# A change to a kernel

A Trainium2 kernel in Tile. Each change is traced through the code before it is run; then its result is given, and at the end why.

## The inputs

From the reference program:

~~~python
D_MODEL = 1024
BATCH = 1
SEQ = 1024
DEPTH = 1
MEM_TOKENS = 256
EPS = 1e-6
GLA_HEADS = 4
GLA_DK = 64
GLA_DV = 128
GLA_GATE_RANK = 16
GLA_GATE_NORM = 16.0
GLA_CHUNK = 64
MLA_HEADS = 8
MLA_Q_RANK = 256
MLA_KV_RANK = 128
MLA_NOPE = 64
MLA_ROPE = 32
MLA_QK = MLA_NOPE + MLA_ROPE
MLA_V = 64
ROPE_THETA = 10000.0
Q_BLOCK = 128
XA_HEADS = 4
XA_HEAD_DIM = 128
D_FF = 2816
CONV_W = 3
GLA_QK_W = GLA_HEADS * GLA_DK
GLA_V_W = GLA_HEADS * GLA_DV
MLA_OUT_W = MLA_HEADS * MLA_V
MIX_WIDTH = GLA_V_W + MLA_OUT_W
IN_SPLITS = (GLA_QK_W, GLA_QK_W, GLA_V_W, GLA_GATE_RANK, GLA_V_W, MLA_Q_RANK, MLA_KV_RANK, MLA_ROPE)
IN_WIDTH = int(sum(IN_SPLITS))
IN_SPLIT_POINTS = tuple(int(p) for p in np.cumsum(IN_SPLITS)[:-1])
kernel_name = "hymba_gla_mla_memxattn_convffn"
~~~

The reference program's inputs, by name, type and shape:

~~~text
x: float32 [1, 1024, 1024]
mem: float32 [1, 256, 1024]
positions: int32 [1, 1024]
norm_mix: float32 [1, 1024]
w_in: float32 [1, 1024, 1968]
gla_gate_w2: float32 [1, 16, 256]
gla_gate_b: float32 [1, 256]
gla_out_norm: float32 [1, 128]
mla_q_a_norm: float32 [1, 256]
mla_w_uq: float32 [1, 256, 768]
mla_kv_a_norm: float32 [1, 128]
mla_w_ukv: float32 [1, 128, 1024]
mla_q_norm: float32 [1, 96]
mla_k_norm: float32 [1, 96]
w_out: float32 [1, 1024, 1024]
norm_xa: float32 [1, 1024]
norm_mem: float32 [1, 1024]
xa_w_q: float32 [1, 1024, 512]
xa_w_kv: float32 [1, 1024, 1024]
xa_q_norm: float32 [1, 128]
xa_k_norm: float32 [1, 128]
xa_w_o: float32 [1, 512, 1024]
norm_ffn: float32 [1, 1024]
ffn_w_gate: float32 [1, 1024, 2816]
ffn_w_up: float32 [1, 1024, 2816]
ffn_conv_w: float32 [1, 3, 2816]
ffn_conv_b: float32 [1, 2816]
ffn_w_down: float32 [1, 2816, 1024]
~~~

## The kernel

This version passes the check below. Parts that the changes do not touch are left out, as marked.

~~~python
from contextlib import ExitStack
import numpy as np
import concourse.bacc as bacc
import concourse.bass as bass
import concourse.tile as tile
from concourse import mybir
from concourse.bass_utils import run_bass_kernel_spmd
from concourse.masks import make_identity
F32 = mybir.dt.float32
F32R = mybir.dt.float32r
BF16 = mybir.dt.bfloat16
I32 = mybir.dt.int32
# ... lines 13 to 15 left out
AX = mybir.AxisListType
P = 128
S = 1024
D = 1024
NB = S // P
KD = D // P
EPS = 1e-6
GH, GDK, GDV, GRANK = 4, 64, 128, 16
MH, MQR, MKVR, NOPE, ROPE, MQK, MV = 8, 256, 128, 64, 32, 96, 64
XH, XD, MEM = 4, 128, 256
F = 2816
NF = F // P
C_Q, C_K, C_V, C_A, C_OG, C_CQ, C_CKV, C_PE, C_END = 0, 256, 512, 1024, 1040, 1552, 1808, 1936, 1968
NEG = -1.0e30
def build(tc, a, out, dbg=None):
    nc = tc.nc
    dbg = dbg or (lambda *_: None)
    es = ExitStack()
    PSUM = bass.MemoryType.PSUM
    const = es.enter_context(tc.tile_pool(name="const", bufs=1))
    big = es.enter_context(tc.tile_pool(name="big", bufs=8))
    def psum(name):
        return tc.tile_pool(name=name, bufs=1, space=PSUM, reuse_waits="tile")
    def pool(name, side=None):
        return tc.tile_pool(name=name, bufs=1, reuse_waits="tile", **({"side": side} if side else {}))
    def k16(shape, dt, name):
        return big.tile(shape, dt, name=name, tag="k16", bufs=8)
    mm = nc.tensor.matmul
    def act(o, i, f, **kw):
        nc.scalar.activation(out=o, in_=i, func=f, **kw)
    def tt(o, x, y, op, eng=None):
        (eng or nc.vector).tensor_tensor(out=o, in0=x, in1=y, op=op)
    def stt(o, x, s, y, op0, op1):
        nc.vector.scalar_tensor_tensor(out=o, in0=x, scalar=s, in1=y, op0=op0, op1=op1)
    def f32(ap):
        return ap.bitcast(F32)
    def split(hi, lo, src, gain=None):
        if gain is None:
            act(hi, src, AF.Copy)
            tt(lo, src, f32(hi), ALU.subtract)
        else:
            act(hi, src, AF.Copy, scale=gain)
            stt(lo, src, gain, f32(hi), ALU.mult, ALU.subtract)
    def mm3(o, pairs, last=True):
        n = len(pairs)
        for i, (lh, ll, rh, rl) in enumerate(pairs):
            mm(o, lhsT=ll, rhs=rh, start=i == 0, stop=False)
            mm(o, lhsT=lh, rhs=rl, start=False, stop=False)
            mm(o, lhsT=lh, rhs=rh, start=False, stop=last and i == n - 1)
    ident = const.tile([P, P], F32, name="ident")
    make_identity(nc, ident)
    identb = const.tile([P, P], BF16, name="identb")
    nc.vector.tensor_copy(out=identb, in_=ident)
    maskb = const.tile([P, P], BF16, name="maskb")
    nc.gpsimd.memset(maskb, 0.0)
    nc.gpsimd.affine_select(out=maskb, in_=maskb, pattern=[[-1, P]], compare_op=ALU.is_ge,
                            fill=NEG, base=0, channel_multiplier=1)
    mask8 = const.tile([P, P], mybir.dt.int8, name="mask8")
    nc.gpsimd.memset(mask8, 1.0)
    nc.gpsimd.affine_select(out=mask8, in_=mask8, pattern=[[1, P]], compare_op=ALU.is_ge,
                            fill=0.0, base=0, channel_multiplier=-1)
    umat = const.tile([P, P], F32, name="umat")
# ... lines 78 to 81 left out
    R_CW, R_CB, R_XQ, R_XK, R_MQ, R_MK, R_NM, R_NX, R_MEM = 0, 66, 88, 89, 90, 91, 92, 100, 108
    cols = const.tile([P, P], F32, name="cols")
    def rows_load():
        rows = p1c.tile([P, P], F32, name="rows")
        nc.vector.memset(rows, 0.0)
        ld = nc.scalar.dma_start
        ld(out=rows[R_NM:R_NM + 8, :], in_=a["norm_mix"].rearrange("o (r c) -> (o r) c", c=P))
        ld(out=rows[R_CW:R_CW + 66, :], in_=a["ffn_conv_w"].rearrange("o w (r c) -> (o w r) c", c=P))
        ld(out=rows[R_CB:R_CB + 22, :], in_=a["ffn_conv_b"].rearrange("o (r c) -> (o r) c", c=P))
        ld(out=rows[R_XQ:R_XQ + 1, :], in_=a["xa_q_norm"])
        ld(out=rows[R_XK:R_XK + 1, :], in_=a["xa_k_norm"])
        ld(out=rows[R_MQ:R_MQ + 1, 0:NOPE], in_=a["mla_q_norm"][:, 0:NOPE])
# ... lines 94 to 100 stand in the diff
    def col(r):
        return cols[:, r:r + 1]
    alr = const.tile([P, NB, GRANK + 1], F32, name="alr")
    sspe = const.tile([P, NB], F32, name="sspe")
    xsrow = const.tile([P, NB, XH], F32, name="xsrow")
    nc.vector.memset(alr[:, :, GRANK:GRANK + 1], 1.0)
    smp = es.enter_context(tc.tile_pool(name="smp", bufs=1))
    def small(shape, name, bufs=3):
        return smp.tile(shape, F32, name=name, tag=name, bufs=bufs)
    def rsqrt(dst, ssq, n, inv, post=None, nm="rs"):
        ms = small([P, 8], nm + "_m", 2)[:, 0:n]
        nc.vector.tensor_scalar(out=ms, in0=ssq, scalar1=inv, scalar2=EPS, op0=ALU.mult, op1=ALU.add)
# ... lines 113 to 115 left out
        nc.vector.tensor_scalar(out=yi, in0=yi, scalar1=-1, scalar2=0x5F3759DF, op0=ALU.mult, op1=ALU.add)
        tq = small([P, 8], nm + "_t", 2)[:, 0:n]
        for i in range(3):
            tt(tq, yy, yy, ALU.mult)
            stt(tq, tq, -0.5, ms, ALU.mult, ALU.mult)
            stt(dst if (i == 2 and post is None) else yy, tq, 1.5, yy, ALU.add, ALU.mult)
        if post is not None:
            nc.vector.tensor_scalar(out=dst, in0=yy, scalar1=post, scalar2=None, op0=ALU.mult)
    epsc = const.tile([P, 1], F32, name="epsc")
    nc.vector.memset(epsc, EPS)
    def rsqrt_act(dst, ssq, n, inv, post=None, nm="ra"):
        yy = small([P, 8], nm + "_y", 2)[:, 0:n]
        act(yy, ssq, AF.Ln, scale=inv, bias=epsc)
        act(yy, yy, AF.Exp, scale=-0.5)
        ms = small([P, 8], nm + "_m", 2)[:, 0:n]
        nc.vector.tensor_scalar(out=ms, in0=ssq, scalar1=inv, scalar2=EPS, op0=ALU.mult, op1=ALU.add)
        tq = small([P, 8], nm + "_t", 2)[:, 0:n]
        tt(tq, yy, yy, ALU.mult)
        stt(tq, tq, -0.5, ms, ALU.mult, ALU.mult)
        stt(yy if post else dst, tq, 1.5, yy, ALU.add, ALU.mult)
        if post is not None:
            nc.vector.tensor_scalar(out=dst, in0=yy, scalar1=post, scalar2=None, op0=ALU.mult)
    def load_piece(pl, dram, r0, c0, n, name, gain=None, kts=2, rb=2, wb=10):
        raw = pl.tile([P, kts, n], F32, name=f"raw_{name}", tag="raw", bufs=rb)
        nc.sync.dma_start(out=raw, in_=dram[r0:r0 + kts * P, c0:c0 + n].rearrange("(k p) n -> p k n", p=P))
        hi = pl.tile([P, kts, n], F32R, name=f"hi_{name}", tag="w", bufs=wb)
        lo = pl.tile([P, kts, n], F32R, name=f"lo_{name}", tag="w", bufs=wb)
        if gain is None:
            split(hi, lo, raw)
        else:
            for j in range(kts):
                split(hi[:, j], lo[:, j], raw[:, j], col(gain + r0 // P + j))
        return hi, lo
    def load_chunk(pl, dram, c0, n, nk, name, gain=None):
        ps = [load_piece(pl, dram, 2 * P * i, c0, n, f"{name}{i}", gain) for i in range(nk // 2)]
        return [(ps[k // 2][0][:, k % 2], ps[k // 2][1][:, k % 2]) for k in range(nk)]
    def transpose_block(srcs, hi, lo, tp):
        for k, s_ in enumerate(srcs):
            nc.tensor.transpose(tp[:, k, :], s_, ident)
        split(hi, lo, tp)
    def xblk(lst, t):
        return lst[t // 4][:, :, (t % 4) * P:(t % 4 + 1) * P]
    def norm_transpose(src, hi, lo, pl, tp, gain=None, tag="hn", nb=2):
        xn = pl.tile([P, D], F32, name="xn", tag=tag, bufs=nb)
        ss = small([P, 1], "nss")
        act(xn, src, AF.Square, accum_out=ss)
        r = small([P, 1], "nr")
        rsqrt_act(r, ss, 1, 1.0 / D)
        if gain is None:
            nc.vector.tensor_scalar(out=xn, in0=src, scalar1=r, scalar2=None, op0=ALU.mult)
# ... lines 166 to 197 stand in the diff
        r = small([P, 1], "nr")
# ... lines 199 to 209 stand in the diff
    rt1 = p1c.tile([P, 6, NB, 16], F32, name="rt1", tag="raw", bufs=2)
    ktab = p1c.tile([P, 4, NB, 16], F32, name="ktab")
    ang, kq, kh, sn, cs, rtmp = [rt1[:, i] for i in range(6)]
    posi = const.tile([P, NB], I32, name="posi")
    nc.scalar.dma_start(out=posi, in_=a["positions"].rearrange("o (t p) -> p (o t)", p=P))
    posf = const.tile([P, NB], F32, name="posf")
    nc.vector.tensor_copy(out=posf, in_=posi)
    inv = const.tile([P, 16], F32, name="inv")
# ... lines 218 to 220 left out
    tt(ang, posf.unsqueeze(2).broadcast_to(shp), inv.unsqueeze(1).broadcast_to(shp), ALU.mult)
    MAGIC = 12582912.0
    nc.vector.tensor_scalar(out=kq, in0=ang, scalar1=float(np.float32(1 / (2 * np.pi))), scalar2=MAGIC,
                            op0=ALU.mult, op1=ALU.add)
    nc.vector.tensor_scalar(out=kq, in0=kq, scalar1=MAGIC, scalar2=None, op0=ALU.subtract)
    nc.vector.tensor_scalar(out=kh, in0=kq, scalar1=MAGIC * 2048, scalar2=None, op0=ALU.add)
# ... lines 227 to 229 left out
    for i in range(4):
        q = 2.0 ** (np.floor(np.log2(rem)) - 11)
        v = np.floor(rem / q) * q if i < 3 else float(np.float32(rem))
        pieces.append(float(v))
        rem -= v
    for i, c in enumerate(pieces):
        stt(ang, kh, -c, ang, ALU.mult, ALU.add)
        stt(ang, kq, -c, ang, ALU.mult, ALU.add)
    PI = float(np.nextafter(np.float32(np.pi), np.float32(0)))
    nc.vector.tensor_scalar(out=ang, in0=ang, scalar1=PI, scalar2=-PI, op0=ALU.min, op1=ALU.max)
    act(sn, ang, AF.Sin)
    act(ang, ang, AF.Abs)
    nc.vector.tensor_scalar(out=ang, in0=ang, scalar1=-1.0, scalar2=float(np.float32(np.pi / 2)),
# ... lines 243 to 271 stand in the diff
        for m_ in range(2):
            for hf in range(2):
                o = pj(512)
                mm3(o, [(W[k][0][:, m_ * P:(m_ + 1) * P], W[k][1][:, m_ * P:(m_ + 1) * P], xh[hf][:, k], xl[hf][:, k])
# ... lines 276 to 281 stand in the diff
    nc.sync.dma_start(out=w2[GRANK:GRANK + 1, :], in_=a["gla_gate_b"])
    qbd = g.tile([P, 2, 2, 2, P], F32, name="qbd")
    attb = [g.tile([P, GH, P], F32, name=f"attb{i}") for i in range(1)]
    st = [g.tile([P, 2, 256], F32, name=f"st{i}") for i in range(2)]
    for z in [qbd] + attb + st:
        nc.gpsimd.memset(z, 0.0)
    def gla(pr):
        tok = slice(pr * 256, (pr + 1) * 256)
        def gt(name, shape=[P, 2, 256], bufs=1):
            return g.tile(shape, F32, name=name, tag=name, bufs=bufs)
        ap_ = gl([GRANK + 1, 2, P], "alrp")
        for b in range(2):
# ... lines 294 to 299 stand in the diff
        la = gt("la")
        act(la, z, AF.Abs)
# ... lines 302 to 307 stand in the diff
                mm(cp[:, hp, b * P:(b + 1) * P], lhsT=la[:, b, hp * P:(hp + 1) * P], rhs=umat, start=True, stop=True)
        cum, e1, e2, e3 = gt("cum"), gt("e1"), gt("e2"), gt("e3")
        nc.vector.tensor_copy(out=cum, in_=cp)
        act(e1, cp, AF.Exp)
        act(e2, cp, AF.Exp, scale=-1.0)
        cv = cum.rearrange("p h (c i) -> p (h c) i", i=64)
        tt(e3.rearrange("p h (c i) -> p (h c) i", i=64), cv[:, :, 63:64].broadcast_to([P, 8, 64]), cv, ALU.subtract)
        act(e3, e3, AF.Exp)
        dec = small([P, 2, 2, 2], "dec", 2)
        nc.vector.tensor_copy(out=dec, in_=e1.rearrange("p h (b c i) -> p h b c i", c=2, i=64)[:, :, :, :, 63])
        d128 = small([P, 2, 2, 1], "d128", 2)
        tt(d128, dec[:, :, :, 0:1], dec[:, :, :, 1:2], ALU.mult)
        e1v = e1.rearrange("p h (b i) -> p h b i", b=2)
        for par in range(2):
            r = slice(64 * par, 64 * par + 64)
            tt(qbd[r, :, :, par], e1v[r], qkT[r, 0:2, tok].rearrange("p h (b i) -> p h b i", b=2), ALU.mult)
        tt(e1, e1, qkT[:, 0:2, tok], ALU.mult)
        tt(e2, e2, qkT[:, 2:4, tok], ALU.mult)
        tt(e3, e3, qkT[:, 2:4, tok], ALU.mult)
        tt(e1v[:, :, :, 64:128], e1v[:, :, :, 64:128], dec[:, :, :, 0:1].broadcast_to([P, 2, 2, 64]), ALU.mult)
        ke2 = cum.rearrange("p h (b i) -> p h b i", b=2)
        e3v = e3.rearrange("p h (b i) -> p h b i", b=2)
# ... lines 330 to 335 stand in the diff
            at = gl([P, GH, P], "att")
            for hp in range(2):
                mm(at[:, 2 * hp:2 * hp + 2], lhsT=e2v[:, hp, b], rhs=qbd[:, hp, b], start=True, stop=True)
# ... lines 339 to 361 stand in the diff
                       start=True, stop=True)
                for par in range(2):
                    r = slice(64 * par, 64 * par + 64)
                    c = slice(128 * par, 128 * par + 128)
                    for hp in range(2):
                        if t == 0:
# ... lines 368 to 373 stand in the diff
            nc.vector.tensor_reduce(out=ss, in_=osq, axis=AX.X, op=ALU.add)
            r = small([P, GH], "gr", 2)
# ... lines 376 to 387 stand in the diff
        nc.vector.tensor_reduce(out=ss[:, 0:1], in_=sq[:, 0:256], axis=AX.X, op=ALU.add)
        nc.vector.tensor_reduce(out=ss[:, 1:2], in_=sq[:, 256:384], axis=AX.X, op=ALU.add)
        nc.vector.tensor_reduce(out=sspe[:, t:t + 1], in_=sq[:, 384:416], axis=AX.X, op=ALU.add)
        nc.vector.tensor_scalar(out=ss[:, 1:2], in0=ss[:, 1:2], scalar1=2.0, scalar2=None, op0=ALU.mult)
        r = small([P, 2], "cr")
        rsqrt(r, ss, 2, 1.0 / MQR)
        act(kpe[:, t], o[:, 384:416], AF.Copy)
        stt(ctm[:, t, 0:256], o[:, 0:256], r[:, 0:1], cgain[:, 0:256], ALU.mult, ALU.mult)
        stt(ctm[:, t, 256:384], o[:, 256:384], r[:, 1:2], cgain[:, 256:384], ALU.mult, ALU.mult)
        rtm = small([P, 16], "rtm", 2)
        tt(krot[:, t, 0:16], kpe[:, t, 0:16], ktab[:, 0, t], ALU.mult)
        tt(rtm, kpe[:, t, 16:32], ktab[:, 1, t], ALU.mult)
        tt(krot[:, t, 0:16], krot[:, t, 0:16], rtm, ALU.subtract)
        tt(krot[:, t, 16:32], kpe[:, t, 16:32], ktab[:, 2, t], ALU.mult)
# ... lines 402 to 452 stand in the diff
        nc.vector.tensor_reduce(out=ss[:, 4:8], in_=sq[:, :, 0:NOPE], axis=AX.X, op=ALU.add)
        nc.vector.tensor_scalar(out=ss[:, 4:8], in0=ss[:, 4:8], scalar1=sspe[:, t:t + 1], scalar2=None, op0=ALU.add)
        sq = m.tile([P, 4, MQK], F32, name="msq", tag="msq", bufs=1)
        tt(sq, qn, qn, ALU.mult, nc.gpsimd)
# ... lines 457 to 463 stand in the diff
        tt(kn[:, :, NOPE:], krot[:, t].unsqueeze(1).broadcast_to([P, 4, ROPE]), rk.broadcast_to([P, 4, ROPE]), ALU.mult)
        rt = m.tile([P, 2, 4, 16], F32, name="rt", tag="rt", bufs=1)
        x1, x2 = qn[:, :, 64:80], qn[:, :, 80:96]
        def tb(i):
            return tab[:, i, t].unsqueeze(1).broadcast_to([P, 4, 16])
        pe_ = nc.gpsimd
        tt(rt[:, 0], x2, tb(1), ALU.mult, pe_)
        tt(rt[:, 1], x1, tb(3), ALU.mult, pe_)
        tt(x1, x1, tb(0), ALU.mult, pe_)
# ... lines 473 to 536 stand in the diff
        KTl = k16([MQK, 4, S], F32R, f"KTl{gi}")
# ... lines 538 to 566 stand in the diff
    qps = psum("qps"); qpc = qps.__enter__()
    def tp3():
        return qpc.tile([P, KD, P], F32, name="tp", tag="tp", bufs=2)
    def pj3(shape=[P, 512], name="pj", bufs=3):
        return qpc.tile(shape, F32, name=name, tag=name, bufs=bufs)
    oh, ol, hh = [], [], []
    for hf in range(2):
        oh.append(k16([P, KD, 512], F32R, f"oh{hf}"))
        ol.append(k16([P, KD, 512], F32R, f"ol{hf}"))
        for t in range(4 * hf, 4 * hf + 4):
            srcs = [og[:, t, k * P:(k + 1) * P] for k in range(4)]
            srcs += [VO[i][:, t, k * P:(k + 1) * P] for i in range(2) for k in range(2)]
            transpose_block(srcs, xblk(oh, t), xblk(ol, t), tp3())
    for hf in range(2):
        hh.append(k16([P, 4, D], F32, f"hh{hf}"))
        nc.sync.dma_start(out=hh[hf], in_=a["x"][hf * 512:(hf + 1) * 512, :].rearrange("(t p) n -> p t n", p=P))
    h_ = [hh[t // 4][:, t % 4] for t in range(NB)]
    for n in range(2):
        W = load_chunk(p3c, a["w_out"], n * 512, 512, KD, f"wo{n}")
        for t in range(NB):
            o = pj3()
            mm3(o, [(xblk(oh, t)[:, k], xblk(ol, t)[:, k], W[k][0], W[k][1]) for k in range(KD)])
            hs = h_[t][:, n * 512:(n + 1) * 512]
            tt(hs, hs, o, ALU.add)
# ... lines 591 to 593 left out
    def hn_half(hf):
        hnh[hf] = k16([P, KD, 512], F32R, f"hnh{hf}")
        hnl[hf] = k16([P, KD, 512], F32R, f"hnl{hf}")
        for t in range(4 * hf, 4 * hf + 4):
            norm_transpose(h_[t], xblk(hnh, t), xblk(hnl, t), p3c, tp3())
    def heads_norm(o, post, dst):
        xs = p3c.tile([P, XH, XD], F32, name="xs", tag="xs", bufs=2)
        act(xs, o.rearrange("p (h d) -> p h d", h=XH), AF.Copy)
        xsq = p3c.tile([P, XH, XD], F32, name="xsq", tag="xsq", bufs=1)
        act(xsq, xs, AF.Square)
        ss = small([P, XH], "xss", 2)
        nc.vector.tensor_reduce(out=ss, in_=xsq, axis=AX.X, op=ALU.add)
        rsqrt_act(dst, ss, XH, 1.0 / XD, post=post)
        return xs
    hn_half(0)
    xk16 = k16([P, 2, XH, MEM], F32R, "xk16")
    mn = k16([P, 2, KD, MEM], F32R, "mn")
# ... lines 611 to 614 left out
    for n in range(2):
        W = load_chunk(p3c, a["xa_w_kv"], n * 512, 512, KD, f"xkv{n}", R_MEM)
        for b in range(2):
            bs = slice(b * P, (b + 1) * P)
            o = pj3()
            mm3(o, [(mn[:, 0, k, bs], mn[:, 1, k, bs], W[k][0], W[k][1]) for k in range(KD)])
            if n == 1:
                nc.vector.tensor_copy(out=xv[:, b], in_=o)
                continue
            r = small([P, XH], "xr", 2)
            xs = heads_norm(o, None, r)
            tt(xs, xs, r.unsqueeze(2).broadcast_to([P, XH, XD]), ALU.mult)
            tp = pj3([P, XH, P], "xt", 1)
            for h in range(XH):
                nc.tensor.transpose(tp[:, h], xs[:, h], ident)
            split(xk16[:, 0, :, bs], xk16[:, 1, :, bs], tp, col(R_XK))
    QX = []
    W = load_chunk(p3c, a["xa_w_q"], 0, 512, KD, "xq", R_NX)
    for hf in range(2):
        if hf:
            hn_half(1)
        qx = k16([P, 2, XH, 512], F32R, f"qx{hf}")
        QX.append(qx)
        for t in range(4 * hf, 4 * hf + 4):
            ts_ = slice((t % 4) * P, (t % 4 + 1) * P)
            o = pj3()
            mm3(o, [(xblk(hnh, t)[:, k], xblk(hnl, t)[:, k], W[k][0], W[k][1]) for k in range(KD)])
            xs = heads_norm(o, float(XD ** -0.5), xsrow[:, t])
            tp = pj3([P, XH, P], "xt", 1)
            for h in range(XH):
                nc.tensor.transpose(tp[:, h], xs[:, h], ident)
            split(qx[:, 0, :, ts_], qx[:, 1, :, ts_], tp, col(R_XQ))
    qps.__exit__(None, None, None)
    p3.__exit__(None, None, None)
    p4 = pool("p4"); p4c = p4.__enter__()
    aps = psum("aps"); apc = aps.__enter__()
    def pa(shape, name, tag, bufs):
        return apc.tile(shape, F32, name=name, tag=tag, bufs=bufs)
# ... lines 653 to 657 left out
    def xa_scores(t):
        hf, ts_ = t // 4, slice((t % 4) * P, (t % 4 + 1) * P)
        s_ = pa([P, XH, MEM], "XS", "XS", 1)
        for h in range(XH):
            mm3(s_[:, h], [(QX[hf][:, 0, h, ts_], QX[hf][:, 1, h, ts_], xk16[:, 0, h], xk16[:, 1, h])])
        mx = small([P, XH], "xmx", 2)
        nc.vector.tensor_reduce(out=mx, in_=s_, axis=AX.X, op=ALU.max, negate=True)
        tt(mx, mx, xsrow[:, t], ALU.mult)
        p = p4c.tile([P, XH, MEM], F32, name="xp", tag="xp", bufs=2)
        rs = small([P, XH], "xrs", 2)
        for h in range(XH):
            act(p[:, h], s_[:, h], AF.Exp, scale=xsrow[:, t, h:h + 1], bias=mx[:, h:h + 1], accum_out=rs[:, h:h + 1])
        ri = small([P, XH], "xri", 2)
        nc.vector.reciprocal(out=ri, in_=rs)
        tt(p, p, ri.unsqueeze(2).broadcast_to([P, XH, MEM]), ALU.mult)
        return p
    def xa_out(t, p):
        hf = t // 4
        op_ = pa([P, XH, P], "XO", "XO", 1)
        for hh_ in range(2):
            tp = pa([P, 2, 2, P], "XPT", "XPT", 1)
            for h in range(2):
                for b in range(2):
                    nc.tensor.transpose(tp[:, h, b], p[:, 2 * hh_ + h, b * P:(b + 1) * P], ident)
            pT = p4c.tile([P, 2, 2, P], F32, name="xpT", tag="xpT", bufs=2)
            if hh_:
                act(pT, tp, AF.Copy)
            else:
                nc.vector.tensor_copy(out=pT, in_=tp)
            for h in range(2):
                h4 = 2 * hh_ + h
                for b in range(2):
                    mm(op_[:, h4], lhsT=xv[:, b, h4 * XD:(h4 + 1) * XD], rhs=pT[:, h, b], start=b == 0, stop=b == 1)
        oT = p4c.tile([P, 2, XH, P], F32R, name="xoT", tag="xoT", bufs=1)
        split(oT[:, 0], oT[:, 1], op_)
        for n in range(2):
            o = pa([P, 512], "xo", "xo", 2)
            mm3(o, [(oT[:, 0, k], oT[:, 1, k], WO[n][k // 2][0][:, k % 2], WO[n][k // 2][1][:, k % 2])
                    for k in range(XH)])
            hs = h_[t][:, n * 512:(n + 1) * 512]
            tt(hs, hs, o, ALU.add)
        if t % 4 == 0:
            fh.append(k16([P, KD, 512], F32R, f"fh{hf}"))
            fl.append(k16([P, KD, 512], F32R, f"fl{hf}"))
        norm_transpose(h_[t], xblk(fh, t), xblk(fl, t), p4c, pa([P, KD, P], "ftp", "ftp", 1), gain=fgain, tag="fn", nb=1)
    p_ = xa_scores(0)
    for t in range(NB):
        p_n = xa_scores(t + 1) if t < NB - 1 else None
# ... lines 706 to 709 left out
    aps.__exit__(None, None, None)
    p4.__exit__(None, None, None)
    xvp.__exit__(None, None, None)
    fp = pool("ffn"); fc = fp.__enter__()
    fps = psum("fps"); fpc = fps.__enter__()
    def fw(dram, f, name):
        raw = fc.tile([P, KD, P], F32, name=f"r{name}", tag="raw", bufs=3)
        nc.sync.dma_start(out=raw, in_=dram[:, f * P:(f + 1) * P].rearrange("(k p) n -> p k n", p=P))
        hi = fc.tile([P, KD, P], F32R, name=f"h{name}", tag="gw", bufs=6)
        lo = fc.tile([P, KD, P], F32R, name=f"l{name}", tag="gw", bufs=6)
        split(hi, lo, raw)
        return hi, lo
    FB = 2
    gbuf = [None]
    def gate_up(f):
# ... lines 725 to 740 left out
        gh, gl = gbuf[0][:, f % FB, 0], gbuf[0][:, f % FB, 1]
        split(gh, gl, c)
        return gh, gl
    def down_w(f):
        raw = fc.tile([P, D], F32, name="rd", tag="raw", bufs=3)
# ... lines 746 to 785 left out
    for name, shape in _INS.items():
# ... lines 787 to 794 left out
~~~

## The check

Each version is built for the chip and then run in the instruction-level simulator with its race detector on. The run must end, and the outputs must be finite and agree with the reference within bounds. A version can fail by a data race, a semaphore race, a deadlock, NaN or inf, wrong values, a read of memory that it has not written, or a refusal by the build. The simulator fills memory that was never written with NaN and refuses most reads of bytes that still belong to an earlier tile. Tile gives a tile its slot at its first write; tiles of one tag take their slots in the order in which the code first writes them, while other ready work may be reordered; a deadlock over slots is found when the kernel is built.

## Change 1, to the kernel above

~~~diff
--- before.py
+++ after.py
@@ -94,7 +94,7 @@
         ld(out=rows[R_MK:R_MK + 1, 0:NOPE], in_=a["mla_k_norm"][:, 0:NOPE])
         ld(out=rows[R_NX:R_NX + 8, :], in_=a["norm_xa"].rearrange("o (r c) -> (o r) c", c=P))
         ld(out=rows[R_MEM:R_MEM + 8, :], in_=a["norm_mem"].rearrange("o (r c) -> (o r) c", c=P))
-        cps = gl([P, P], "cps")
+        cps = pj(P, name="cps")
         nc.tensor.transpose(cps, rows, ident)
         nc.vector.tensor_copy(out=cols, in_=cps)
         nc.vector.memset(cols[64:96, R_MQ:R_MQ + 2], 1.0)
@@ -166,32 +166,46 @@
         else:
             stt(xn, src, r, gain, ALU.mult, ALU.mult)
         transpose_block([xn[:, k * P:(k + 1) * P] for k in range(KD)], hi, lo, tp)
-    glps = psum("glps"); gps = glps.__enter__()
-    def gl(shape, name):
-        return gps.tile(shape, F32, name=name, tag="gl", bufs=1)
+    sched = tc.manual_schedule(engines={mybir.EngineType.PE})
+    sched.__enter__()
+    active = []
+    def bg(n=1, width=2):
+        for _ in range(n):
+            if not active:
+                return
+            gen = active.pop(0)
+            try:
+                next(gen)
+            except StopIteration:
+                continue
+            active.insert(min(width - 1, len(active)), gen)
+    def drain():
+        while active:
+            bg()
+    psx = psum("psx"); pxc = psx.__enter__()
+    def pj(n=512, shape=None, name="pj"):
+        t_ = pxc.tile(shape or [P, 512], F32, name=name, tag="pj", bufs=3)
+        return t_ if shape else t_[:, 0:n]
+    yx = psum("yx"); yxc = yx.__enter__()
+    def tp1():
+        return yxc.tile([P, KD, P], F32, name="tp", tag="tp", bufs=2)
     p1 = pool("p1"); p1c = p1.__enter__()
-    pp = psum("p1ps"); ppc = pp.__enter__()
     xp = pool("xp", "right"); xpc = xp.__enter__()
     xh = [k16([P, KD, 512], F32R, f"xh{i}") for i in range(2)]
     xl = [k16([P, KD, 512], F32R, f"xl{i}") for i in range(2)]
-    def bcast(pl, name, o, src):
+    def bcast(o, src):
         nc.scalar.dma_start(out=o, in_=src.partition_broadcast(P).rearrange("p o n -> p (o n)"))
         return o
     cgain = p1c.tile([P, 384], F32, name="cgain")
     ogain = p1c.tile([P, GDV], F32, name="ogain")
     kpe = p1c.tile([P, NB, ROPE], F32, name="kpe")
-    def pj(n, name="pj"):
-        return ppc.tile([P, 512], F32, name=name, tag="pj", bufs=3)[:, 0:n]
-    def tp1():
-        return ppc.tile([P, KD, P], F32, name="tp", tag="tp", bufs=2)
-    for t in range(NB):
+    xbs = []
+    def xload(t):
         xb = xpc.tile([P, D], F32, name="xb", tag="xb", bufs=3)
         nc.sync.dma_start(out=xb, in_=a["x"][t * P:(t + 1) * P, :])
-        if t == 0:
-            rows_load()
-            bcast(p1c, "cg", cgain[:, 0:256], a["mla_q_a_norm"])
-            bcast(p1c, "cg", cgain[:, 256:384], a["mla_kv_a_norm"])
-            bcast(p1c, "og", ogain, a["gla_out_norm"])
+        xbs.append(xb)
+    def xnorm(t):
+        xb = xbs[t]
         ss = small([P, 1], "nss")
         tp = tp1()
         act(tp.rearrange("p k i -> p (k i)"), xb, AF.Square, accum_out=ss)
@@ -199,11 +213,43 @@
         rsqrt(r, ss, 1, 1.0 / D)
         nc.vector.tensor_scalar(out=xb, in0=xb, scalar1=r, scalar2=None, op0=ALU.mult)
         transpose_block([xb[:, k * P:(k + 1) * P] for k in range(KD)], xblk(xh, t), xblk(xl, t), tp)
+    xload(0)
+    rows_load()
+    bcast(cgain[:, 0:256], a["mla_q_a_norm"])
+    bcast(cgain[:, 256:384], a["mla_kv_a_norm"])
+    bcast(ogain, a["gla_out_norm"])
+    def chunk(c0, n, name, consume, pre=None):
+        W = load_chunk(p1c, a["w_in"], c0, n, KD, name, R_NM)
+        for t in range(NB):
+            if pre:
+                pre(t)
+            o = pj(n)
+            for k in range(KD):
+                x_h, x_l = xblk(xh, t)[:, k], xblk(xl, t)[:, k]
+                mm(o, lhsT=x_l, rhs=W[k][0], start=k == 0, stop=False)
+                mm(o, lhsT=x_h, rhs=W[k][1], start=False, stop=False)
+                mm(o, lhsT=x_h, rhs=W[k][0], start=False, stop=k == KD - 1)
+                if k % 2:
+                    bg()
+            consume(o, t)
+    og = k16([P, NB, 512], F32, "og")
+    def use_og1(o, t):
+        act(alr[:, t, 0:GRANK], o[:, 0:GRANK], AF.Copy)
+        act(og[:, t, 0:256], o[:, GRANK:272], AF.Silu)
+    def use_og2(o, t):
+        act(og[:, t, 256:512], o, AF.Silu)
+        tt(og[:, t].rearrange("p (h v) -> p h v", h=GH), og[:, t].rearrange("p (h v) -> p h v", h=GH),
+           ogain.unsqueeze(1).broadcast_to([P, GH, GDV]), ALU.mult, nc.gpsimd)
+    def pre0(t):
+        if t == 0:
+            xnorm(0)
+        if t + 1 < NB:
+            xload(t + 1)
+            xnorm(t + 1)
+    chunk(C_A, 272, "wa", use_og1, pre0)
     xp.__exit__(None, None, None)
-    def proj(W, n, t):
-        o = pj(n)
-        mm3(o, [(xblk(xh, t)[:, k], xblk(xl, t)[:, k], W[k][0], W[k][1]) for k in range(KD)])
-        return o
+    yx.__exit__(None, None, None)
+    chunk(C_A + 272, 256, "wg", use_og2)
     tab = const.tile([P, 4, NB, 16], F32, name="tab")
     krot = const.tile([P, NB, ROPE], F32, name="krot")
     shp = [P, NB, 16]
@@ -243,29 +289,13 @@
                             op0=ALU.mult, op1=ALU.add)
     act(cs, ang, AF.Sin)
     rg = const.tile([P, 2, ROPE], F32, name="rg")
-    bcast(const, "rg", rg[:, 0], a["mla_q_norm"][:, NOPE:])
-    bcast(const, "rg", rg[:, 1], a["mla_k_norm"][:, NOPE:])
+    bcast(rg[:, 0], a["mla_q_norm"][:, NOPE:])
+    bcast(rg[:, 1], a["mla_k_norm"][:, NOPE:])
     for j, o in ((0, tab), (1, ktab)):
         g1 = rg[:, j, 0:16].unsqueeze(1).broadcast_to(shp)
         g2 = rg[:, j, 16:32].unsqueeze(1).broadcast_to(shp)
         for i, (x, g_) in enumerate(((cs, g1), (sn, g2), (cs, g2), (sn, g1))):
             tt(o[:, i], x, g_, ALU.mult)
-    og = k16([P, NB, 512], F32, "og")
-    vt = k16([P, NB, 512], F32, "vt")
-    c0 = C_V
-    for ci, n in enumerate((348, 346, 346)):
-        W = load_chunk(p1c, a["w_in"], c0, n, KD, f"wv{ci}", R_NM)
-        for t in range(NB):
-            o = proj(W, n, t)
-            for lo_, hi_, dst, kind in ((C_V, C_A, vt, 0), (C_A, C_OG, alr, 0), (C_OG, C_CQ, og, 1)):
-                x0, x1 = max(lo_, c0), min(hi_, c0 + n)
-                if x0 < x1:
-                    (act(dst[:, t, x0 - lo_:x1 - lo_], o[:, x0 - c0:x1 - c0], AF.Silu) if kind else
-                     nc.vector.tensor_copy(out=dst[:, t, x0 - lo_:x1 - lo_], in_=o[:, x0 - c0:x1 - c0]))
-            if ci == 2:
-                tt(og[:, t].rearrange("p (h v) -> p h v", h=GH), og[:, t].rearrange("p (h v) -> p h v", h=GH),
-                   ogain.unsqueeze(1).broadcast_to([P, GH, GDV]), ALU.mult, nc.gpsimd)
-        c0 += n
     qkT = k16([P, 4, S], F32, "qkT")
     for mh in range(2):
         W = load_chunk(p1c, a["w_in"], C_Q + 256 * mh, 256, KD, f"wq{mh}", R_NM)
@@ -276,6 +306,10 @@
                         for k in range(KD)])
                 act(qkT[:, 2 * mh + m_, hf * 512:(hf + 1) * 512], o, AF.Copy, scale=(GDK ** -0.5 if mh == 0 else 1.0))
     tc.keep_in_program_order(nc.scalar.preload_act_table_set("natural_log_exp_and_others"))
+    vt = k16([P, NB, 512], F32, "vt")
+    gps = psum("gps"); gpc = gps.__enter__()
+    def gl(shape, name):
+        return gpc.tile(shape, F32, name=name, tag="gl", bufs=5)
     glp = pool("gla", "right"); g = glp.__enter__()
     w2 = g.tile([GRANK + 1, 256], F32, name="w2")
     nc.sync.dma_start(out=w2[0:GRANK, :], in_=a["gla_gate_w2"])
@@ -294,6 +328,7 @@
             nc.tensor.transpose(ap_[:, b], alr[:, 2 * pr + b, :], ident)
         alT = gt("alT", [GRANK + 1, 2, P])
         nc.vector.tensor_copy(out=alT, in_=ap_)
+        yield
         z = gl([P, 2, 256], "z")
         for b in range(2):
             mm(z[:, b], lhsT=alT[:, b], rhs=w2, start=True, stop=True)
@@ -302,6 +337,8 @@
         act(la, la, AF.Exp, scale=-1.0)
         act(la, la, AF.Ln, bias=1.0)
         stt(la, z, 0.0, la, ALU.min, ALU.subtract)
+        yield
+        yield
         cp = gl([P, 2, 256], "cum")
         for hp in range(2):
             for b in range(2):
@@ -330,6 +367,10 @@
         e2v = e2.rearrange("p h (b i) -> p h b i", b=2)
         tt(ke2[:, :, :, 0:64], e3v[:, :, :, 0:64], dec[:, :, :, 1:2].broadcast_to([P, 2, 2, 64]), ALU.mult)
         nc.gpsimd.tensor_copy(out=ke2[:, :, :, 64:128], in_=e3v[:, :, :, 64:128])
+        yield
+        yield
+        yield
+        yield
         for b in range(2):
             t = 2 * pr + b
             s_old, s_new = st[t % 2], st[(t + 1) % 2]
@@ -339,23 +380,16 @@
             for hp in range(2):
                 mm(at[0:64, 2 * hp:2 * hp + 2, 64:128], lhsT=e3v[:, hp, b, 0:64], rhs=qbd[:, hp, b, :, 64:128],
                    start=True, stop=True)
-            ab = attb[0]
-            nc.vector.copy_predicated(out=ab, mask=mask8.unsqueeze(1).broadcast_to([P, GH, P]), data=at)
-            o = gl([P, GH, GDV], "go")
-            for h in range(GH):
-                hp = h // 2
-                if t and h % 2 == 0:
-                    mm(o[:, h:h + 2].rearrange("p h v -> p (h v)"), lhsT=e1v[:, hp, b], rhs=s_old[:, hp, :],
-                       start=True, stop=False)
-                mm(o[:, h], lhsT=ab[:, h], rhs=vt[:, t, h * P:(h + 1) * P], start=t == 0, stop=(t == 0) or h % 2 == 1)
-            osb = gt("osb", [P, GH, GDV])
-            act(osb, o, AF.Copy)
             if t < NB - 1:
                 kt = gl([P, 256], "ket")
                 for hp in range(2):
                     nc.tensor.transpose(kt[:, hp * P:(hp + 1) * P], ke2[:, hp, b], ident)
                 ktm = gt("ktm", [P, 256])
                 act(ktm, kt, AF.Copy)
+            ab = attb[0]
+            nc.vector.copy_predicated(out=ab, mask=mask8.unsqueeze(1).broadcast_to([P, GH, P]), data=at)
+            yield
+            if t < NB - 1:
                 ds = gl([P, 2, 256], "dS")
                 for hp in range(2):
                     mm(ds[:, hp], lhsT=ktm[:, hp * P:(hp + 1) * P], rhs=vt[:, t, hp * 256:(hp + 1) * 256],
@@ -368,6 +402,16 @@
                             nc.vector.tensor_copy(out=s_new[r, hp, c], in_=ds[r, hp, c])
                         else:
                             stt(s_new[r, hp, c], s_old[r, hp, c], d128[r, hp, b], ds[r, hp, c], ALU.mult, ALU.add)
+                yield
+            o = gl([P, GH, GDV], "go")
+            for h in range(GH):
+                hp = h // 2
+                if t and h % 2 == 0:
+                    mm(o[:, h:h + 2].rearrange("p h v -> p (h v)"), lhsT=e1v[:, hp, b], rhs=s_old[:, hp, :],
+                       start=True, stop=False)
+                mm(o[:, h], lhsT=ab[:, h], rhs=vt[:, t, h * P:(h + 1) * P], start=t == 0, stop=(t == 0) or h % 2 == 1)
+            osb = gt("osb", [P, GH, GDV])
+            act(osb, o, AF.Copy)
             osq = la.rearrange("p b (h v) -> p (b h) v", v=GDV)
             act(osq, osb, AF.Square)
             ss = small([P, GH], "gss", 2)
@@ -376,12 +420,19 @@
             rsqrt_act(r, ss, GH, 1.0 / GDV, nm="rg")
             tt(osb, osb, r.unsqueeze(2).broadcast_to([P, GH, GDV]), ALU.mult)
             tt(og[:, t], og[:, t], osb.rearrange("p h v -> p (h v)"), ALU.mult)
-    for i in range(4):
-        gla(i)
+            yield
+    def gla_all():
+        for i in range(4):
+            yield from gla(i)
+    active.append(gla_all())
+    def use_v(j):
+        def f(o, t):
+            nc.vector.tensor_copy(out=vt[:, t, 256 * j:256 * (j + 1)], in_=o)
+        return f
+    chunk(C_V, 256, "wv0", use_v(0))
+    chunk(C_V + 256, 256, "wv1", use_v(1))
     ctm = k16([P, NB, 384], F32, "ctm")
-    W = load_chunk(p1c, a["w_in"], C_CQ, 416, KD, "wc", R_NM)
-    for t in range(NB):
-        o = proj(W, 416, t)
+    def use_c(o, t):
         sq = p1c.tile([P, 416], F32, name="csq", tag="csq", bufs=1)
         act(sq, o, AF.Square)
         ss = small([P, 2], "css")
@@ -402,51 +453,48 @@
         rtm = small([P, 16], "rtm", 2)
         tt(rtm, kpe[:, t, 0:16], ktab[:, 3, t], ALU.mult)
         tt(krot[:, t, 16:32], krot[:, t, 16:32], rtm, ALU.add)
-    pp.__exit__(None, None, None)
+    chunk(C_CQ, 416, "wc", use_c)
     p1.__exit__(None, None, None)
-    mlp = pool("mla"); m = mlp.__enter__()
-    mps = psum("mps"); mpc = mps.__enter__()
+    ppl = pool("prep"); m = ppl.__enter__()
     AH = 2
-    NPB = 4
-    prn = [0, 0]
-    def pr_(shape, name):
-        prn[0] += 1
-        if prn[1] and prn[0] % 2:
-            return gl(shape, name)
-        return mpc.tile(shape, F32, name=name, tag="pr", bufs=1)
     def mla_weights(gi):
-        qh = m.tile([P, 2, 384], F32R, name="uqh", tag="uqh", bufs=1)
-        ql = m.tile([P, 2, 384], F32R, name="uql", tag="uql", bufs=1)
+        qh = m.tile([P, 2, 384], F32R, name="uqh", tag="uqh", bufs=2)
+        ql = m.tile([P, 2, 384], F32R, name="uql", tag="uql", bufs=2)
         for k in range(2):
-            raw = m.tile([P, 384], F32, name="uqraw", tag="uraw", bufs=1)
+            raw = m.tile([P, 384], F32, name="uqraw", tag="uraw", bufs=2)
             nc.sync.dma_start(out=raw, in_=a["mla_w_uq"][k * P:(k + 1) * P, gi * 384:(gi + 1) * 384])
             split(qh[:, k], ql[:, k], raw)
-        raw = m.tile([P, 512], F32, name="ukraw", tag="uraw", bufs=1)
+        raw = m.tile([P, 512], F32, name="ukraw", tag="uraw", bufs=2)
         nc.sync.dma_start(out=raw, in_=a["mla_w_ukv"][:, gi * 512:(gi + 1) * 512])
-        kh_ = m.tile([P, 512], F32R, name="ukh", tag="ukh", bufs=1)
-        kl_ = m.tile([P, 512], F32R, name="ukl", tag="ukl", bufs=1)
+        kh_ = m.tile([P, 512], F32R, name="ukh", tag="ukh", bufs=2)
+        kl_ = m.tile([P, 512], F32R, name="ukl", tag="ukl", bufs=2)
         split(kh_, kl_, raw)
         return qh, ql, kh_, kl_
-    def mla_prep(gi, t, wts, KTh, KTl, V):
-        prn[1] = gi
-        qh, ql, kh_, kl_ = wts
+    qt_ready = {}
+    qt_pool = [None]
+    def mla_prep(gi, t):
+        if gi == len(grps):
+            grps.append(group(gi))
+        (qh, ql, kh_, kl_), KTh, KTl, vo = grps[gi]
+        V = vo[:, 0]
         tok = slice(t * P, (t + 1) * P)
-        cp = pr_([P, 3, P], "ctp")
+        cp = pj(shape=[P, 3, P], name="ctp")
         for k in range(3):
             nc.tensor.transpose(cp[:, k], ctm[:, t, k * P:(k + 1) * P], ident)
-        ch = m.tile([P, 3, P], F32R, name="cTh", tag="cTh", bufs=1)
-        cl = m.tile([P, 3, P], F32R, name="cTl", tag="cTl", bufs=1)
+        ch = m.tile([P, 3, P], F32R, name="cTh", tag="cTh", bufs=2)
+        cl = m.tile([P, 3, P], F32R, name="cTl", tag="cTl", bufs=2)
         split(ch, cl, cp)
+        yield
         ss = small([P, 8], "mss", 2)
-        kv = pr_([P, 512], "kv")
+        kv = pj(shape=[P, 512], name="kv")
         mm3(kv, [(ch[:, 2], cl[:, 2], kh_, kl_)])
         kv4 = kv.rearrange("p (h x) -> p h x", h=4)
-        kn = m.tile([P, 4, MQK], F32, name="kn", tag="kn", bufs=1)
+        kn = m.tile([P, 4, MQK], F32, name="kn", tag="kn", bufs=2)
         act(kn[:, :, 0:NOPE], kv4[:, :, 0:NOPE], AF.Copy)
         act(V[:, t].rearrange("p (h v) -> p h v", h=4), kv4[:, :, NOPE:], AF.Copy)
-        q = pr_([P, 384], "q")
+        q = pj(384, name="q")
         mm3(q, [(ch[:, k], cl[:, k], qh[:, k], ql[:, k]) for k in range(2)])
-        qn = m.tile([P, 4, MQK], F32, name="qn", tag="qn", bufs=1)
+        qn = m.tile([P, 4, MQK], F32, name="qn", tag="qn", bufs=2)
         act(qn.rearrange("p h x -> p (h x)"), q, AF.Copy)
         sq = m.tile([P, 4, MQK], F32, name="msq", tag="msq", bufs=1)
         tt(sq[:, :, 0:NOPE], kn[:, :, 0:NOPE], kn[:, :, 0:NOPE], ALU.mult, nc.gpsimd)
@@ -457,7 +505,7 @@
         nc.vector.tensor_reduce(out=ss[:, 0:4], in_=sq, axis=AX.X, op=ALU.add)
         r8 = small([P, 8], "mr", AH + 2)
         rsqrt_act(r8, ss, 8, 1.0 / MQK, nm="rm")
-        srow = small([P, 4], "srow", AH + 2)
+        srow = small([P, 4], "srow", AH + 3)
         nc.vector.tensor_scalar(out=srow, in0=r8[:, 0:4], scalar1=float(MQK ** -0.5), scalar2=None, op0=ALU.mult)
         rk = r8[:, 4:8].unsqueeze(2)
         tt(kn[:, :, 0:NOPE], kn[:, :, 0:NOPE], rk.broadcast_to([P, 4, NOPE]), ALU.mult)
@@ -473,64 +521,22 @@
         tt(x1, x1, rt[:, 0], ALU.subtract, pe_)
         tt(x2, x2, tb(2), ALU.mult, pe_)
         tt(x2, x2, rt[:, 1], ALU.add, pe_)
-        kp = pr_([MQK, 4, P], "kTp")
+        yield
+        yield
+        yield
+        kp = pj(shape=[MQK, 4, P], name="kTp")
         for h in range(4):
             nc.tensor.transpose(kp[:, h], kn[:, h], ident)
         split(KTh[:, :, tok], KTl[:, :, tok], kp, cols[0:MQK, R_MK:R_MK + 1])
-        qp = pr_([MQK, 4, P], "qTp")
+        qp = pj(shape=[MQK, 4, P], name="qTp")
         for h in range(4):
             nc.tensor.transpose(qp[:, h], qn[:, h], ident)
-        QTh = m.tile([MQK, 4, P], F32R, name="QTh", tag="QTh", bufs=AH + 1)
-        QTl = m.tile([MQK, 4, P], F32R, name="QTl", tag="QTl", bufs=AH + 1)
+        QTh = qt_pool[0].tile([MQK, 4, P], F32R, name="QTh", tag="QTh", bufs=AH + 1)
+        QTl = qt_pool[0].tile([MQK, 4, P], F32R, name="QTl", tag="QTl", bufs=AH + 1)
         split(QTh, QTl, qp, cols[0:MQK, R_MQ:R_MQ + 1])
-        return QTh, QTl, srow
+        qt_ready[gi, t] = (QTh, QTl, srow)
     evac = [0]
-    def mla_attn(gi, t, QTh, QTl, srow, KTh, KTl, V, O):
-        nb = t + 1
-        parts = [(0, nb)] if nb <= 4 else [(0, (nb + 1) // 2), ((nb + 1) // 2, nb)]
-        nh = len(parts)
-        ops_ = mpc.tile([P, 4, MV], F32, name="mo", tag="O", bufs=1)
-        rs = small([P, 2, 4], "mrs", 2)
-        for h in range(4):
-            sb, pb = [], []
-            mx = small([P, 2], "mx")
-            for b, (k0, k1) in enumerate(parts):
-                s_ = mpc.tile([P, 4, P], F32, name="S", tag="S", bufs=5)
-                sv = s_[:, 0:k1 - k0].rearrange("p k i -> p (k i)")
-                sb.append((s_, sv))
-                ks = slice(k0 * P, k1 * P)
-                mm3(sv, [(QTh[:, h], QTl[:, h], KTh[:, h, ks], KTl[:, h, ks])], last=b < nh - 1)
-                if b == nh - 1:
-                    mm(s_[:, k1 - k0 - 1], lhsT=identb, rhs=maskb, start=False, stop=True)
-                nc.vector.tensor_reduce(out=mx[:, b:b + 1], in_=sv, axis=AX.X, op=ALU.max, negate=True)
-            nb_ = small([P, 1], "nb")
-            if nh == 1:
-                tt(nb_, mx[:, 0:1], srow[:, h:h + 1], ALU.mult)
-            else:
-                stt(nb_, mx[:, 0:1], mx[:, 1:2], srow[:, h:h + 1], ALU.min, ALU.mult)
-            for b, (k0, k1) in enumerate(parts):
-                p = m.tile([P, 4, P], F32, name="p", tag="p", bufs=NPB)
-                act(p[:, 0:k1 - k0].rearrange("p k i -> p (k i)"), sb[b][1], AF.Exp, scale=srow[:, h:h + 1],
-                    bias=nb_, accum_out=rs[:, b, h:h + 1])
-                pb.append(p)
-            for b, (k0, k1) in enumerate(parts):
-                tp = sb[b][0]
-                for k in range(k0, k1):
-                    nc.tensor.transpose(tp[:, k - k0], pb[b][:, k - k0], ident)
-                pT = m.tile([P, 4, P], F32, name="pT", tag="pT", bufs=3)
-                evac[0] += 1
-                if evac[0] % 2:
-                    nc.vector.tensor_copy(out=pT[:, 0:k1 - k0], in_=tp[:, 0:k1 - k0])
-                else:
-                    act(pT[:, 0:k1 - k0], tp[:, 0:k1 - k0], AF.Copy)
-                for k in range(k0, k1):
-                    mm(ops_[:, h], lhsT=pT[:, k - k0], rhs=V[:, k, h * MV:(h + 1) * MV], start=k == 0, stop=k == t)
-        ri = small([P, 4], "mri", 2)
-        if nh == 2:
-            tt(rs[:, 0], rs[:, 0], rs[:, 1], ALU.add)
-        nc.vector.reciprocal(out=ri, in_=rs[:, 0])
-        tt(O[:, t].rearrange("p (h v) -> p h v", h=4), ops_, ri.unsqueeze(2).broadcast_to([P, 4, MV]), ALU.mult)
-    VO = []
+    VO, grps = [], []
     def group(gi):
         wts = mla_weights(gi)
         KTh = k16([MQK, 4, S], F32R, f"KTh{gi}")
@@ -538,29 +544,110 @@
         vo = k16([P, 2, NB, 256], F32, f"vo{gi}")
         VO.append(vo[:, 1])
         return wts, KTh, KTl, vo
-    grps = [group(0)]
-    todo = [(gi, t) for gi in range(2) for t in range(NB)]
-    ready = []
-    def advance():
-        if todo:
-            gi, t = todo.pop(0)
-            if gi == len(grps):
-                grps.append(group(gi))
-            G = grps[gi]
-            ready.append(mla_prep(gi, t, G[0], G[1], G[2], G[3][:, 0]))
-    for _ in range(AH):
-        advance()
-    for gi in range(2):
-        for t in range(NB):
-            advance()
-            G = grps[gi]
-            mla_attn(gi, t, *ready.pop(0), G[1], G[2], G[3][:, 0], G[3][:, 1])
+    blocks = [(gi, t) for gi in range(2) for t in range(NB)]
+    started = [0]
+    def start(upto):
+        while started[0] < min(upto, len(blocks)):
+            active.append(mla_prep(*blocks[started[0]]))
+            started[0] += 1
+    qtp = None
+    while active:
+        bg()
+    glp.__exit__(None, None, None)
+    gps.__exit__(None, None, None)
     dbg("ogla", og)
+    atp = pool("attn", "right"); am = atp.__enter__()
+    qt_pool[0] = am
+    aps_ = psum("aps_"); mpc = aps_.__enter__()
+    start(2)
+    class Blk:
+        pass
+    def stage_a(u):
+        gi, t, h = u.gi, u.t, u.h
+        u.nb = nb = t + 1
+        u.parts = parts = [(0, nb)] if nb <= 4 else [(0, (nb + 1) // 2), ((nb + 1) // 2, nb)]
+        nh = len(parts)
+        QTh, QTl, srow = qt_ready[gi, t]
+        _, KTh, KTl, vo = grps[gi]
+        if h == 0:
+            u.blk.ops = mpc.tile([P, 4, MV], F32, name="mo", tag="O", bufs=1)
+            u.blk.rs = small([P, 2, 4], "mrs", 3)
+        sb = []
+        u.sb, u.pb = sb, []
+        mx = small([P, 2], "mx")
+        for b, (k0, k1) in enumerate(parts):
+            s_ = mpc.tile([P, 4, P], F32, name="S", tag="S", bufs=4)
+            sv = s_[:, 0:k1 - k0].rearrange("p k i -> p (k i)")
+            sb.append((s_, sv))
+            ks = slice(k0 * P, k1 * P)
+            mm3(sv, [(QTh[:, h], QTl[:, h], KTh[:, h, ks], KTl[:, h, ks])], last=b < nh - 1)
+            if b == nh - 1:
+                mm(s_[:, k1 - k0 - 1], lhsT=identb, rhs=maskb, start=False, stop=True)
+            nc.vector.tensor_reduce(out=mx[:, b:b + 1], in_=sv, axis=AX.X, op=ALU.max, negate=True)
+        nb_ = small([P, 1], "nb")
+        if nh == 1:
+            tt(nb_, mx[:, 0:1], srow[:, h:h + 1], ALU.mult)
+        else:
+            stt(nb_, mx[:, 0:1], mx[:, 1:2], srow[:, h:h + 1], ALU.min, ALU.mult)
+        for b, (k0, k1) in enumerate(parts):
+            p = am.tile([P, 4, P], F32, name="p", tag="p", bufs=5)
+            act(p[:, 0:k1 - k0].rearrange("p k i -> p (k i)"), sb[b][1], AF.Exp, scale=srow[:, h:h + 1],
+                bias=nb_, accum_out=u.blk.rs[:, b, h:h + 1])
+            u.pb.append(p)
+    def stage_b(u):
+        u.pT = []
+        for b, (k0, k1) in enumerate(u.parts):
+            tp = u.sb[b][0]
+            for k in range(k0, k1):
+                nc.tensor.transpose(tp[:, k - k0], u.pb[b][:, k - k0], ident)
+            pT = am.tile([P, 4, P], F32, name="pT", tag="pT", bufs=3)
+            evac[0] += 1
+            if evac[0] % 2:
+                nc.vector.tensor_copy(out=pT[:, 0:k1 - k0], in_=tp[:, 0:k1 - k0])
+            else:
+                act(pT[:, 0:k1 - k0], tp[:, 0:k1 - k0], AF.Copy)
+            u.pT.append(pT)
+    def stage_c(u):
+        gi, t, h = u.gi, u.t, u.h
+        V, O = grps[gi][3][:, 0], grps[gi][3][:, 1]
+        for b, (k0, k1) in enumerate(u.parts):
+            for k in range(k0, k1):
+                mm(u.blk.ops[:, h], lhsT=u.pT[b][:, k - k0], rhs=V[:, k, h * MV:(h + 1) * MV], start=k == 0, stop=k == t)
+        if h == 3:
+            rs = u.blk.rs
+            ri = small([P, 4], "mri", 2)
+            if len(u.parts) == 2:
+                tt(rs[:, 0], rs[:, 0], rs[:, 1], ALU.add)
+            nc.vector.reciprocal(out=ri, in_=rs[:, 0])
+            tt(O[:, t].rearrange("p (h v) -> p h v", h=4), u.blk.ops, ri.unsqueeze(2).broadcast_to([P, 4, MV]), ALU.mult)
+    qb, qc = [], []
+    def flush(lb, lc):
+        while len(qc) > lc:
+            stage_c(qc.pop(0))
+        while len(qb) > lb:
+            u = qb.pop(0)
+            stage_b(u)
+            qc.append(u)
+    for bi, (gi, t) in enumerate(blocks):
+        start(bi + AH + 1)
+        while (gi, t) not in qt_ready:
+            bg()
+        blk = Blk()
+        for h in range(4):
+            u = Blk()
+            u.gi, u.t, u.h, u.blk = gi, t, h, blk
+            stage_a(u)
+            qb.append(u)
+            flush(2 if t < 4 else 1, 0)
+            bg(1 if t < 4 else 2)
+    flush(0, 0)
+    flush(0, 0)
     dbg("omla0", VO[0]); dbg("omla1", VO[1])
-    mps.__exit__(None, None, None)
-    mlp.__exit__(None, None, None)
-    glp.__exit__(None, None, None)
-    glps.__exit__(None, None, None)
+    sched.__exit__(None, None, None)
+    aps_.__exit__(None, None, None)
+    atp.__exit__(None, None, None)
+    ppl.__exit__(None, None, None)
+    psx.__exit__(None, None, None)
     xvp = pool("xv"); xvc = xvp.__enter__()
     xv = xvc.tile([P, 2, 512], F32, name="xv")
     p3 = pool("p3"); p3c = p3.__enter__()
~~~

### Trace

1. The diff, hunk by hunk.
- `cps` moves from `gl` to `pj(P, name="cps")`.
- A PE `manual_schedule`, the generator runner `bg`/`drain`, and PSUM pools `psx` (tag `pj`, 3 buffers) and `yx` (tag `tp`, 2 buffers) replace `glps` and `p1ps`.
- The x loads become `xload`/`xnorm`, called from `pre0`. `chunk` runs projections and calls `bg()` on odd `k`.
- The old three-part loop over v, a and og goes. `og` is now filled by `use_og1`/`use_og2`, `vt` by `use_v(0)`/`use_v(1)`.
- `gps` (tag `gl`, 5 buffers) opens later. `gla` becomes a generator with yields, and its `ds` block moves ahead of `o`.
- `active.append(gla_all())` comes before the two v chunks. `use_c` runs through `chunk`.
- `mla_prep` becomes a generator using `pj`. Pool `mla` splits into `prep` and `attn`, and attention is staged as `stage_a/b/c` with queues `qb`, `qc`.

2. PSUM banks. A `[P, 512]` fp32 tile is 2 KiB, one bank; `[P, KD, P]` is 4 KiB, two banks. First phase: 3 + 2 x 2 = 7. After `yx.__exit__`, `gps` adds 5 to 3, making 8. After `gps.__exit__`, `aps_` has O 1 and S 4, again 8 with `pj`. The Trainium skill gives 8 banks per partition, so it fits exactly.

3. Is `pj` defined before `rows_load` uses it? `rows_load()` is called after `xload(0)`, when `pj`, `p1c` and `xpc` all exist. `rows` is memset first, and `cols` is written before `load_piece` uses `col(gain...)`. Closed.

4. Does `chunk(C_A, 272, ...)` read `xh` before it is written? At t=0 `pre0` runs `xnorm(0)` and `xnorm(1)`; at t=3, `xnorm(4)`; at t=7, none. Block t is written before the matmuls of t. `xb` has 3 buffers and, in code order, one is live at a time. The columns: 16 for `alr`, then 256 of og, then 256 from `C_A + 272` = 1296 to 1552 = `C_OG + 512`. `use_og2` multiplies the whole row, both halves being filled by then. Closed.

5. Tag `k16`, 8 slots. First writes: four x tiles, `og`, `qkT`, `vt`, `ctm`: eight. `vt` and `ctm` each get a slot that no tile held before. `KTh0`, `KTl0`, `vo0` and the three tiles of group 1 take the four x slots plus those of `qkT` and `vt`, all free once `wc` is finished. No slot cycle appears here.

6. Background matters from `active.append(gla_all())`. During the chunks before it, `active` is empty and `bg` returns. Next comes `chunk(C_V, 256, "wv0", use_v(0))`. Each t calls `bg()` at k = 1, 3, 5, 7, so four advances per t, before `consume(o, t)` of that t.

Yields of `gla(0)` before the b loop: one after `alT`, two after `la`, four after `ke2`, seven in all. In b=0: `at`, `ket`, `ktm`, `copy_predicated`, then yield number 8. The 9th advance runs the `ds` matmuls.

Advances 1 to 4 fall in t=0, 5 to 8 in t=1, and the 9th at t=2, k=1.

7. What does the 9th advance read? `mm(ds[:, hp], lhsT=ktm[...], rhs=vt[:, t, hp * 256:(hp + 1) * 256]` with gla's t=0. For hp=0 it reads `vt[:, 0, 0:256]`, written by `use_v(0)` at t=0, two blocks earlier. For hp=1 it reads `vt[:, 0, 256:512]`.

Who writes that? `use_v(j)` writes `vt[:, t, 256 * j:256 * (j + 1)]`; columns 256 to 511 come only from `use_v(1)`, in `chunk(C_V + 256, 256, "wv1", use_v(1))`, which is issued after all of `wv0`. The first block of that chunk is consumed after 32 advances of `wv0` and four more.

8. Could some line hold the generator back? `bg` pops the head, calls `next(gen)` and reinserts it; it has no test of readiness. `gla_all` is the only member of `active`. Could the scheduler put the later write first? Tile tracks dependencies in program order: the read comes before the write, so the `wv1` copy is made to wait for the matmul, not the reverse. PE order is also held by the manual schedule. The old loop wrote all of `vt` before `gla(0)` started; that order is gone.

9. What is in the bytes? `vt` is the seventh `k16` tile, in a slot nothing else used, so columns 256 to 511 of block 0 are unwritten, hence NaN-filled in the simulator. The partial write of columns 0 to 255 gave the tile its slot, so the tile itself is legitimately open. The read continues: the 10th advance reads `vt[:, t, h * P:(h + 1) * P]` for h = 2, 3, the same bytes. Left alone, the NaN would go through `ds` into `s_new` and through `o` into `og`.

10. Remaining places. SBUF with p1 and `gla`: p1's largest tags still come from the 416-wide chunk as before, and `gla` is unchanged. `prep` at about 38 KiB with `gla` at about 25, or with `attn` at about 28, stays below p1 plus `gla`, about 72. No growth of `p1` or `gla` at the peak; `smp` grows by one more `srow` and one more `mrs` buffer.

Attention slots: for t >= 4 one waiting unit holds 2 S tiles and the new one 2, making 4 of 4; at t=3 to 4, two single-part units plus 2 make 4. `pT` holds at most 2 of 3, since `flush` runs `stage_c` before `stage_b`. `QTh` holds blocks bi to bi+2 in 3 slots. `bg` alternates only the first two generators, matching `bufs=2` on `cTh` and `kn`. `VO` blocks and the two final `flush(0, 0)` calls finish every unit. These close.

11. Forecast: building should get through, with no bank overrun or slot cycle found. The failure met first is fixed by program order and holds on every schedule: the `ds` matmul at the ninth background step reads `vt[:, 0, 256:512]` before `wv1` has written it. Reading unwritten memory is the cause; NaN in an output would be its later sign.

Verdict before the run: it reads memory that it has not written, or goes out of bounds (chance of passing: 4 in 100).

### Result

The version read memory that it had not written, or went out of bounds.

~~~text
RuntimeError: Attempt to read data for sbuf tensor vt_1213 (id: 130) accessed memory that's uninitialized
~~~

## Trying a fix

Steps 7 to 9 found this: `vt_1213` in the message is `vt`, read by the `ds` matmul before `use_v(1)` fills columns 256 to 511. The repair must start `gla_all()` only after `wv0`; its pace then keeps it behind `wv1`, and no yield changes.

~~~diff
--- before.py
+++ after.py
@@ -425,5 +425,4 @@
         for i in range(4):
             yield from gla(i)
-    active.append(gla_all())
     def use_v(j):
         def f(o, t):
@@ -431,4 +430,5 @@
         return f
     chunk(C_V, 256, "wv0", use_v(0))
+    active.append(gla_all())
     chunk(C_V + 256, 256, "wv1", use_v(1))
     ctm = k16([P, NB, 384], F32, "ctm")
~~~

In `wv1`, advances 9 and 12, the `ds` reads of blocks 0 and 1, fall at t=2, after both copies. The next pair reads at 22 and 25, at t=5 and 6; later pairs' reads come during `wc`, with `vt` full. The 51 yields still end within the 64 advances of `wv1` and `wc`. No tile or slot is added. The remaining risk is a second fault in the staged attention, which the first run never reached. Chance of passing: 85 in 100.

The patched version passed the check.

The run confirms that starting `gla_all()` after `wv0` is enough for the check; the patched version was not run on a chip. The patch cures the fault and gives up the background steps of `gla` inside `wv0`. One word is too strong: "must start `gla_all()` only after `wv0`". A yield loop before the `ds` matmul, held until both halves of block t are written, would also mend it. As patched, the order rests on the count of yields.

## Why change 1 failed

Rule: a read issued before its bytes' only writer takes whatever lies there, because the dependencies follow the order in which the code issues the two. It follows from the code and the message. Before the change, the v loop finished before `gla(0)` began. A chip would be harmed too (not run): leftover bytes would enter `s_new` and `og`.

The trace in hindsight. The forecast was right. Steps 6 and 7 decided it, and both hold on a recount. Step 8's remark that the manual schedule holds PE order is a guess about the builder, but the verdict needs only the program order of read and write. The result settles what the unwritten half held: the checker called it uninitialized. The patched version's pass shows that no second fault was hidden behind this one in the check.

To carry over. When a producer loop is split into column chunks and its consumer becomes a generator advanced inside those chunks, count the advances to each read and check that every column range it takes was already written, not just the first chunk's.
